# Earlier preparation of the second FFN's block operands on ScalarE and VectorE, a wait between plain steps, and filler matmuls on TensorE in the last mixer tile

A Trainium2 kernel in raw Bass, reviewed for correctness before it was run.

## The reference

~~~python
import jax, jax.numpy as jnp
from jax import lax
import numpy as np
D_MODEL = 1024
BATCH = 1
SEQ = 512
DEPTH = 1
HEAD_DIM = 64
N_HEADS_SB = 8
N_HEADS_FOX = 8
D_SB = N_HEADS_SB * HEAD_DIM
D_FOX = N_HEADS_FOX * HEAD_DIM
D_MIX = D_SB + D_FOX
D_IN = 3 * D_SB + 3 * D_FOX + N_HEADS_FOX
D_FF = 2816
D_PLE = 256
BLOCK_Q = 128
EPS = 1e-6
FFN_RES_WEIGHT = 0.5
FORGET_BIAS_INIT = 3.0
kernel_name = "hybrid_stickbreak_fox_macaron_block"
def rms_norm(x, g):
    xf = x.astype(jnp.float32)
    y = xf * lax.rsqrt(jnp.mean(xf * xf, axis=-1, keepdims=True) + EPS)
    return (y * g.astype(jnp.float32)).astype(x.dtype)
def swiglu(h, w_gate, w_up, w_down):
    return (jax.nn.silu(h @ w_gate) * (h @ w_up)) @ w_down
def split_heads(t, n_heads):
    b, s, _ = t.shape
    return t.reshape(b, s, n_heads, HEAD_DIM).transpose(0, 2, 1, 3)
def merge_heads(t):
    b, h, s, d = t.shape
    return t.transpose(0, 2, 1, 3).reshape(b, s, h * d)
def stick_breaking_block(q_blk, k_pre, v_pre, q_start):
    n_q = q_blk.shape[2]
    n_k = k_pre.shape[2]
    z = jnp.einsum('bhqd,bhkd->bhqk', q_blk.astype(jnp.float32), k_pre.astype(jnp.float32)) * (HEAD_DIM ** -0.5)
    t_idx = q_start + jnp.arange(n_q)[:, None]
    s_idx = jnp.arange(n_k)[None, :]
    causal = s_idx < t_idx
    log_1m_beta = jnp.where(causal, jax.nn.log_sigmoid(-z), 0.0)
    tail = lax.cumsum(log_1m_beta, axis=3, reverse=True) - log_1m_beta
    a = jnp.where(causal, jnp.exp(jax.nn.log_sigmoid(z) + tail), 0.0)
    return jnp.einsum('bhqk,bhkd->bhqd', a, v_pre.astype(jnp.float32))
def forgetting_block(q_blk, k_pre, v_pre, fcum_q, fcum_k, q_start):
    n_q = q_blk.shape[2]
    n_k = k_pre.shape[2]
    logits = jnp.einsum('bhqd,bhkd->bhqk', q_blk.astype(jnp.float32), k_pre.astype(jnp.float32)) * (HEAD_DIM ** -0.5)
    logits = logits + fcum_q[..., :, None] - fcum_k[..., None, :]
    t_idx = q_start + jnp.arange(n_q)[:, None]
    s_idx = jnp.arange(n_k)[None, :]
    logits = jnp.where(s_idx <= t_idx, logits, -jnp.inf)
    w = jax.nn.softmax(logits, axis=-1)
    return jnp.einsum('bhqk,bhkd->bhqd', w, v_pre.astype(jnp.float32))
def token_mixer(h, w_in, b_forget, sb_group_g, fox_group_g, w_out):
    b, s, _ = h.shape
    proj = h @ w_in
    o = np.cumsum([0, D_SB, D_SB, D_SB, D_FOX, D_FOX, D_FOX, N_HEADS_FOX])
    q_sb = split_heads(proj[..., o[0]:o[1]], N_HEADS_SB)
    k_sb = split_heads(proj[..., o[1]:o[2]], N_HEADS_SB)
    v_sb = split_heads(proj[..., o[2]:o[3]], N_HEADS_SB)
    q_fx = split_heads(proj[..., o[3]:o[4]], N_HEADS_FOX)
    k_fx = split_heads(proj[..., o[4]:o[5]], N_HEADS_FOX)
    v_fx = split_heads(proj[..., o[5]:o[6]], N_HEADS_FOX)
    f_logit = proj[..., o[6]:o[7]].astype(jnp.float32) + b_forget.astype(jnp.float32)
    fcum = lax.cumsum(jax.nn.log_sigmoid(f_logit), axis=1).transpose(0, 2, 1)
    outs_sb, outs_fx = [], []
    for i in range(s // BLOCK_Q):
        s0 = i * BLOCK_Q
        s1 = s0 + BLOCK_Q
        outs_sb.append(stick_breaking_block(q_sb[:, :, s0:s1], k_sb[:, :, :s1], v_sb[:, :, :s1], s0))
        outs_fx.append(forgetting_block(q_fx[:, :, s0:s1], k_fx[:, :, :s1], v_fx[:, :, :s1],
                                        fcum[:, :, s0:s1], fcum[:, :, :s1], s0))
    o_sb = merge_heads(jnp.concatenate(outs_sb, axis=2))
    o_fx = merge_heads(jnp.concatenate(outs_fx, axis=2))
    merged = jnp.concatenate([rms_norm(o_sb, sb_group_g), rms_norm(o_fx, fox_group_g)], axis=-1)
    return merged.astype(h.dtype) @ w_out
def setup_inputs(seed: int = 0) -> dict:
    key = jax.random.key(seed)
    ks = iter(jax.random.split(key, 32))
    def dense(shape, fan_in):
        return jax.random.normal(next(ks), (DEPTH,) + shape, jnp.float32) * (fan_in ** -0.5)
    def gain(dim):
        return 1.0 + 0.02 * jax.random.normal(next(ks), (DEPTH, dim), jnp.float32)
    inp = {}
    inp["x"] = jax.random.normal(next(ks), (BATCH, SEQ, D_MODEL), jnp.float32)
    inp["p"] = jax.random.normal(next(ks), (DEPTH, BATCH, SEQ, D_PLE), jnp.float32)
    inp["ffn1_pre_g"] = gain(D_MODEL)
    inp["ffn1_w_gate"] = dense((D_MODEL, D_FF), D_MODEL)
    inp["ffn1_w_up"] = dense((D_MODEL, D_FF), D_MODEL)
    inp["ffn1_w_down"] = dense((D_FF, D_MODEL), D_FF)
    inp["ffn1_post_g"] = gain(D_MODEL)
    inp["mix_pre_g"] = gain(D_MODEL)
    inp["w_in"] = dense((D_MODEL, D_IN), D_MODEL)
    inp["b_forget"] = FORGET_BIAS_INIT + 0.5 * jax.random.normal(next(ks), (DEPTH, N_HEADS_FOX), jnp.float32)
    inp["sb_group_g"] = gain(D_SB)
    inp["fox_group_g"] = gain(D_FOX)
    inp["w_out"] = dense((D_MIX, D_MODEL), D_MIX)
    inp["mix_post_g"] = gain(D_MODEL)
    inp["ffn2_pre_g"] = gain(D_MODEL)
    inp["ffn2_w_gate"] = dense((D_MODEL, D_FF), D_MODEL)
    inp["ffn2_w_up"] = dense((D_MODEL, D_FF), D_MODEL)
    inp["ffn2_w_down"] = dense((D_FF, D_MODEL), D_FF)
    inp["ffn2_post_g"] = gain(D_MODEL)
    inp["ple_pre_g"] = gain(D_MODEL)
    inp["w_ple_gate"] = dense((D_MODEL, D_MODEL), D_MODEL)
    inp["w_ple_proj"] = dense((D_PLE, D_MODEL), D_PLE)
    inp["ple_post_g"] = gain(D_MODEL)
    return inp
def reference(x, p, ffn1_pre_g, ffn1_w_gate, ffn1_w_up, ffn1_w_down, ffn1_post_g,
              mix_pre_g, w_in, b_forget, sb_group_g, fox_group_g, w_out, mix_post_g,
              ffn2_pre_g, ffn2_w_gate, ffn2_w_up, ffn2_w_down, ffn2_post_g,
              ple_pre_g, w_ple_gate, w_ple_proj, ple_post_g):
    for i in range(DEPTH):
        f1 = swiglu(rms_norm(x, ffn1_pre_g[i]), ffn1_w_gate[i], ffn1_w_up[i], ffn1_w_down[i])
        x = x + FFN_RES_WEIGHT * rms_norm(f1, ffn1_post_g[i])
        m = token_mixer(rms_norm(x, mix_pre_g[i]), w_in[i], b_forget[i],
                        sb_group_g[i], fox_group_g[i], w_out[i])
        x = x + rms_norm(m, mix_post_g[i])
        f2 = swiglu(rms_norm(x, ffn2_pre_g[i]), ffn2_w_gate[i], ffn2_w_up[i], ffn2_w_down[i])
        x = x + FFN_RES_WEIGHT * rms_norm(f2, ffn2_post_g[i])
        gate = jax.nn.sigmoid(rms_norm(x, ple_pre_g[i]) @ w_ple_gate[i])
        e = gate * (p[i] @ w_ple_proj[i])
        x = x + rms_norm(e, ple_post_g[i])
    return x
_drawn_inputs = setup_inputs
def setup_inputs(seed=0):
    import zlib
    import numpy as np
    out = dict(_drawn_inputs(seed))
    spreads = {}
    factors = {'ffn1_pre_g': 3.938,
     'ffn1_post_g': 5.565,
     'mix_pre_g': 3.333,
     'sb_group_g': 23.919,
     'fox_group_g': 24.442,
     'mix_post_g': 12.32,
     'ffn2_pre_g': 24.019,
     'ffn2_post_g': 37.685,
     'ple_pre_g': 33.9,
     'ple_post_g': 24.111}
    for name, (base, spread) in spreads.items():
        noise = np.random.default_rng([zlib.crc32(name.encode()), seed]).standard_normal(out[name].shape)
        drawn = base * np.exp(spread * noise) if base else spread * noise
        out[name] = __import__('jax').numpy.asarray(drawn.astype(out[name].dtype))
    for name, factor in factors.items():
        out[name] = (out[name] * factor).astype(out[name].dtype)
    return out
~~~

## The kernel before

This version passed the check below.

Parts that the change does not touch are left out, as marked.

~~~python
import concourse.bass as bass
from concourse import mybir
from contextlib import ExitStack
P = 128
SEQ = 512
D = 1024
DC = D // P
FF = 2816
FC = FF // P
HEADS = 8
HD = 64
TILES = HEADS // 2
D_PLE = 256
TB = SEQ // P
EPS = 1e-6
MASKED = -1e30
GAINS = [("ffn1_pre_g", 8), ("ffn1_post_g", 8), ("mix_pre_g", 8), ("sb_group_g", 4), ("fox_group_g", 4),
         ("mix_post_g", 8), ("ffn2_pre_g", 8), ("ffn2_post_g", 8), ("ple_pre_g", 8)]
GAIN_AT = {}
GAIN_ROWS = 0
for _name, _rows in GAINS:
    GAIN_AT[_name] = GAIN_ROWS
    GAIN_ROWS += _rows
SLOTS = 4
STEP_UNITS = 8
STEPS = FC // 2
PLAIN = 3
UP_UNITS = PLAIN * STEP_UNITS
FAST = STEPS - PLAIN
BLOCKS = 7
DOWN_UNITS = 2 * FC
TILE_UNITS = 12
PARTS = DC
PAIR_UNITS = 3
OUT_UNITS = PARTS + PAIR_UNITS * (DC // 2)
EARLY = 6
TAIL_STEPS = 2
BODY_STEPS = STEPS - TAIL_STEPS
TAIL_UNITS = 4 * TAIL_STEPS
PLE_UNITS = 20
U_UP = [0, UP_UNITS + DOWN_UNITS + TILES * TILE_UNITS + OUT_UNITS]
U_DOWN = [u + UP_UNITS for u in U_UP]
U_MIX = U_DOWN[0] + DOWN_UNITS
U_OUT = U_MIX + TILES * TILE_UNITS
U_PAIR = U_OUT + PARTS
PAIR_ORDER = [(0, 0), (1, 0), (0, 1), (0, 2), (1, 1), (1, 2), (2, 0), (2, 1), (2, 2), (3, 0), (3, 1), (3, 2)]
UNITS = U_DOWN[1] + DOWN_UNITS
K_G1, K_T1, K_T2, K_T3, K_G2, K_T4, K_U2 = range(BLOCKS)
SUM_T1, SUM_T3, SUM_T2, SUM_T4 = range(1, 5)
BLOCK_SUM = {K_T1: SUM_T1, K_T2: SUM_T2, K_T3: SUM_T3, K_T4: SUM_T4}
RAW_G1, RAW_U1, RAW_U2, RAW_G2 = range(4)
BLOCK_RAW = [RAW_G1, RAW_G1, RAW_G1, RAW_U1, RAW_G2, RAW_G1, RAW_U2]
BLOCK_BANK = [0, 1, 3, 2, 0, 2, 1]
RING = [0, 1, 2, 3, 4, 5, 1, 2, 0, 3, 4, 1, 2, 5]
RING_FREE = [18, 20, 22, 24, 22, 24]
X_SUM = [4, 9, 11, 10, 8, 8, 12]
X_PARTS = 8 + 4 + BLOCKS
# ... lines 58 to 62 left out
ALIAS_ROW = 28
HID_ROWS = [(36, 38), (18, 42)]
def ple_low_row(i):
    return i + (20 if i < 16 else 24)
MIX_PAIRS = [(3, 4), (2, 5), (0, 1)]
MIX_FIRST = [(2, 0), (2, 1), (2, 2), (3, 0), (3, 1), (3, 2), (0, 2), (0, 1), (1, 2), (0, 0), (1, 0), (1, 1)]
MIX_BANK = [0, 1, 7, 4, 6, 5]
Z_AT = {0: (0, 0, 512), 3: (1, 0, 128), 1: (1, 128, 384), 2: (2, 0, 256)}
Z_BANKS = [[0], [3, 1], [2]]
Z_W = [512, 512, 256]
Z_COLS = sum(Z_W)
PART_BANKS = [[(4,), (7, 4), (4,)], [(7,), (4, 0), (1,)]]
PART_AT = [[(0,), (1, 2), (3,)], [(4,), (5, 6), (7,)]]
PART_ROW = [2, 3, 4, 5, 6, 7, 0, 1]
EVICTED = PARTS - 2
T_PART = [2, 5]
BANK4_FREE = {2: 1, 3: 3, 5: 4}
L_AT = {3: (0, 0, 512), 2: (1, 0, 384), 0: (1, 384, 128), 1: (2, 0, 256)}
PROJ_BANK = [5, 6, 7, 4] * 2
GATE_BANK = [5, 6, 7, 4] * 2
XT_BANK = [1, 2, 3, 0] * 2
LAST_COLS = [slice(0, 256), slice(256, 512)]
LAST_BANK = 5
HALVES = [slice(0, 256), slice(256, 512)]
X_PIECES = [(0, 1), (1, 2), (2, 4), (4, 6), (6, 8)]
X_PIECE = [i for i, (first, end) in enumerate(X_PIECES) for _ in range(first, end)]
N_FFN1_PRE, N_FFN1_POST, N_MIX_PRE, N_SB, N_FOX, N_MIX_POST, N_FFN2_PRE, N_FFN2_POST, N_PLE_PRE = range(9)
SQ_AT = [0, 8, 17, 25, 29, 33, 42, 50, 59, 67]
ADD_AT = [0, 7, 12, 19, 23, 27, 32, 39, 44, 51]
SUM_AT = [0, 1, 3, 4, 5, 6, 8, 9, 11, 12]
HALVED = [N_FFN1_POST, N_FFN2_POST]
ORDER = [range(8), [4, 5, 6, 7, 0, 1, 2, 3], range(8), range(8)]
FIRST_THREE = [(0, 0), (0, 1), (1, 0)]
SECOND_AHEAD = [(), (), (0,), (1, 2), (3,), (4,), (5, 6), (7,)]
# ... lines 97 to 102 left out
def build(nc, t, out):
    f32, f32r = mybir.dt.float32, mybir.dt.float32r
    ALU, ACT, AX = mybir.AluOpType, mybir.ActivationFunctionType, mybir.AxisListType.X
    MUL, ADD, SUB, MAX, MIN = ALU.mult, ALU.add, ALU.subtract, ALU.max, ALU.min
    def ds(start, size):
        return bass.ds(start, size)
    with ExitStack() as ctx:
        def sb(name, shape, dt=f32):
            return ctx.enter_context(nc.sbuf_tensor(name, shape, dt))
        def sem(name):
            return ctx.enter_context(nc.semaphore(name))
# ... lines 114 to 141 left out
        def pair(ap):
            return ap.rearrange("p r n -> p (r n)")
        def over_rows(first, count):
            return over[:, first - ALIAS_ROW:first - ALIAS_ROW + count, :]
        xc = [[big[:, 2 * BLOCKS * part + 2 * j:2 * BLOCKS * part + 2 * j + 2, :].rearrange("p r (c n) -> p (r c) n", n=2 * P)
# ... lines 147 to 150 left out
        TOK = [slice(0, 2 * P), slice(2 * P, SEQ)]
# ... lines 152 to 195 left out
        bank = [ctx.enter_context(nc.psum_tensor(f"bank{i}", [P, SEQ], f32)) for i in range(8)]
        Z, O_BANK, G_BANK, L_BANKS, T_BANK = bank[0:3], bank[3], bank[4], [bank[5], bank[6]], bank[7]
        LAST_Y = [bank[7], bank[2]]
        PT_BANKS = [L_BANKS[1], L_BANKS[0], T_BANK]
# ... lines 200 to 245 left out
        def _(sp):
# ... lines 247 to 252 left out
            def load_unit(u, slot, src, k, size=4 * P):
                if not isinstance(u, int) or u >= SLOTS:
                    sp.wait_ge(w_lo, u - SLOTS + 1)
                dst = w_raw[:, slot, 0:size].rearrange("p (k n) -> p k n", k=k)
                sp.dma_start(dst, src).then_inc(raw_loaded[slot], 16)
            def load_fast(f, q, w):
                par = q % 2
# ... lines 260 to 412 left out
        def _(pool):
            n = [0]
            def settle(ins):
                n[0] += 1
                ins.then_inc(zeroed, 1)
            pool.memset(ones[:, :], 1.0).then_inc(consts, 1)
            settle(pool.memset(ident[:, :], 0.0))
            settle(pool.memset(const_in[:, 0, :], 0.0))
# ... lines 421 to 450 left out
        CONSTS, IDENT = 10, 4
# ... lines 452 to 458 left out
        def _(act):
            def split_hi(u, slot, after=None):
                if after is not None:
                    act.wait_ge(w_used, after)
                if isinstance(u, int):
# ... lines 464 to 477 left out
            def squares(n, k, src, c=slice(0, SEQ)):
                if k >= 2:
                    act.wait_ge(added, ADD_AT[n] + max(1, k - 2))
                act.activation(sq[:, k % 2, c], src, ACT.Square).then_inc(squared, 1)
            def factor(n, slot, s_bank, count, half=0, c=slice(0, SEQ)):
                act.wait_ge(summed, SUM_AT[n] + half + 1)
                act.activation(rms[:, slot, c], s_bank[:, c], ACT.Ln, bias=eps_col[:, :], scale=1.0 / count).then_inc(ln_done, 1)
                act.wait_ge(ln_done, SUM_AT[n] + half + 1)
                act.activation(rms[:, slot, c], rms[:, slot, c], ACT.Exp, scale=-0.5).then_inc(rms_ready, 1)
# ... lines 487 to 500 left out
            def block_split_hi(f, q, k):
# ... lines 502 to 512 left out
                act.activation(ring[0][place], raw_set[q % 2][BLOCK_RAW[k]], ACT.Copy).then_inc(block_hi, 1)
            def x_hi(f, j):
                act.wait_ge(x_sum, 12 * f + X_SUM[j])
                act.activation(xc[0][j], x_src[j], ACT.Copy).then_inc(xc_hi, 1)
            def hid_split_hi(f, s, slot):
                act.activation(hid[slot][0], hidden_f[:, ds(2 * s, 2), :], ACT.Copy).then_inc(hid_hi, 1)
            def up(f, pre_bank):
                n = N_FFN1_PRE if f == 0 else N_FFN2_PRE
                def split(u):
                    split_hi(U_UP[f] + u, u % SLOTS, after=U_UP[f] + u - SLOTS + 1)
                def hidden(s):
                    for a in range(2):
                        act.wait_ge(gate_out, 2 * (PLAIN * f + s) + a + 1)
                        act.activation(plain_tmp[a], plain_tmp[a], ACT.Silu).then_inc(silu_done, 1)
                if f == 0:
                    split(10)
                    factor(n, 0, pre_bank, D)
                    split(11)
                    hidden(0)
                    for u in range(12, 20):
                        split(u)
                        for j in {13: (0,), 16: (1,), 17: (2, 3), 18: (4, 5), 19: (6,)}.get(u, ()):
                            x_hi(f, j)
                    hidden(1)
                    split(20)
                    split(21)
                else:
                    split(12)
                    factor(n, 0, pre_bank, D)
                    split(13)
                    split(14)
                    x_hi(f, 0)
                    split(15)
                    hidden(0)
                    for u in range(16, 20):
                        split(u)
                        for j in {17: (1,), 18: (2, 3), 19: (4, 5)}.get(u, ()):
                            x_hi(f, j)
                    hidden(1)
                    split(20)
                    x_hi(f, 6)
                    split(21)
                block_split_hi(f, 0, K_G1)
                split(22)
                split(23)
                block_split_hi(f, 0, K_T1)
                block_split_hi(f, 0, K_T2)
                for q in range(FAST):
                    par, at = q % 2, FAST * f + q
                    last = q == FAST - 1
                    used = BLOCKS * at
                    block_split_hi(f, q, K_T3)
                    if q == 0:
                        hidden(2)
                    else:
                        act.wait_ge(gate2_done, at)
                        act.activation(sil[1 - par][:, 1, :], sil[1 - par][:, 1, :], ACT.Silu).then_inc(silu2_done, 1)
                    block_split_hi(f, q, K_G2)
                    act.wait_ge(block_used, used + K_G1 + 1)
                    if q >= 2:
                        act.wait_ge(fast_h, at - 1)
                    elif q == 1:
                        act.wait_ge(h_f, 2 * PLAIN * (f + 1))
                    act.activation(sil[par][:, 0, :], bank[4 * (1 - par)][:, :], ACT.Copy).then_inc(g1_copied, 1)
                    block_split_hi(f, q, K_T4)
                    block_split_hi(f, q, K_U2)
                    if not last:
                        block_split_hi(f, q + 1, K_G1)
                        block_split_hi(f, q + 1, K_T1)
                    else:
                        act.wait_ge(block_lo, BLOCKS * (FAST * f + FAST - 1))
                        act.wait_ge(h_f, 2 * PLAIN * f + 2)
                        hid_split_hi(f, 0, 0)
                        for i in range(2):
# ... lines 587 to 590 left out
                    act.activation(sil[par][:, 0, :], bank[4 * (1 - par)][:, :], ACT.Silu).then_inc(silu1_done, 1)
                    if not last:
                        block_split_hi(f, q + 1, K_T2)
                act.wait_ge(gate2_done, FAST * (f + 1))
# ... lines 595 to 669 left out
            def softplus(hd):
                for b in range(3):
                    e = el[:, 512 * b:512 * b + Z_W[b]]
                    act.wait_ge(z_done, 3 * hd + b + 1)
                    act.activation(e, Z[b][:, 0:Z_W[b]], ACT.Abs).then_inc(absz, 1)
                    act.wait_ge(absz, 3 * hd + b + 1)
                    act.activation(e, e, ACT.Exp, scale=-1.0).then_inc(exp_z, 1)
                    act.wait_ge(exp_z, 3 * hd + b + 1)
                    act.activation(e, e, ACT.Ln, bias=1.0).then_inc(lnz, 1)
                for b in range(3):
                    c = slice(512 * b, 512 * b + Z_W[b])
                    act.wait_ge(sp_full, 3 * hd + b + 1)
                    act.activation(sp_r[0][:, c], spf[:, c], ACT.Copy).then_inc(sp_hi, 1)
            def mixer_start():
# ... lines 684 to 711 left out
                ahead(U_MIX, 0, TILE_UNITS, 11)
            def mixer_tile(j, more):
                for hh in range(2):
                    hd = 2 * j + hh
# ... lines 716 to 745 left out
                    for b in range(3):
                        c = slice(512 * b, 512 * b + Z_W[b])
                        act.activation(el[:, c], Z[b][:, 0:Z_W[b]], ACT.Exp).then_inc(a_exp, 1)
                        act.wait_ge(a_exp, 3 * hd + b + 2)
                        act.activation(sp_r[0][:, c], el[:, c], ACT.Copy).then_inc(a_hi, 1)
# ... lines 751 to 878 left out
            for b in range(TB):
# ... lines 880 to 900 left out
                act.preload_act_table_set("natural_log_exp_and_others")
                if not last:
                    square(2 * b)
                    square(2 * b + 1)
# ... lines 905 to 909 left out
        def _(dve):
# ... lines 911 to 996 left out
            def make_t4(f, q):
                dve.wait_ge(block_lo, BLOCKS * (FAST * f + q) + K_G2 + 1)
                add_block(f, q, RAW_G1, RAW_G2, RAW_G2)
            def x_part(f, i):
                at = 12 * f
                if i < DC:
# ... lines 1003 to 1009 left out
                    dve.tensor_tensor(xs[K_T3], xn[:, 0:4, TOK[0]], xn[:, 0:4, TOK[1]], SUB).then_inc(x_sum, 1)
                elif i == DC + 2:
                    dve.wait_ge(x_sum, at + DC + 1)
                    dve.tensor_tensor(xs[K_T2], xs[K_T1], xn[:, 0:4, TOK[0]], ADD).then_inc(x_sum, 1)
                elif i == DC + 3:
                    dve.wait_ge(x_sum, at + DC + 3)
                    dve.tensor_tensor(xs[K_U2], xs[K_T2], xn[:, 4:8, TOK[0]], SUB).then_inc(x_sum, 1)
                else:
                    j = i - DC - 4
                    dve.wait_ge(xc_hi, BLOCKS * f + j + 1)
                    dve.tensor_tensor(xc[1][j], x_src[j], plain(xc[0][j]), SUB).then_inc(xc_lo, 1)
            def hid_split_lo(f, s, slot):
                dve.wait_ge(hid_hi, STEPS * f + 1 + s)
                dve.tensor_tensor(hid[slot][1], hidden_f[:, ds(2 * s, 2), :], plain(hid[slot][0]), SUB).then_inc(hid_lo, 1)
            def up(f):
                n = N_FFN1_PRE if f == 0 else N_FFN2_PRE
                def split(u):
                    lo_of(U_UP[f] + u + 1, u % SLOTS)
                def plain_out(s):
                    banks = bank[4 * (s % 2):4 * (s % 2) + 4]
                    done = U_UP[f] + STEP_UNITS + STEP_UNITS * s
                    if s == 0 and f == 1:
                        done += 4
                    dve.wait_ge(w_used, done)
                    for a in range(2):
                        dve.tensor_tensor(plain_tmp[a], banks[a][:, :], rms[:, 0, :], MUL).then_inc(gate_out, 1)
                    for a in range(2):
                        dve.scalar_tensor_tensor(plain_tmp[2 + a], banks[2 + a][:, :], -1.0, rms[:, 0, :], MUL, MUL)\
                           .then_inc(up_out, 1)
                    for a in range(2):
                        at = 2 * (PLAIN * f + s) + a + 1
                        dve.wait_ge(silu_done, at)
                        dve.wait_ge(up_out, at)
                        dve.tensor_tensor(hidden_f[:, 2 * s + a, :], plain_tmp[a], plain_tmp[2 + a], MUL).then_inc(h_f, 1)
                if f == 0:
                    split(10)
                    split(11)
                    dve.wait_ge(rms_ready, SUM_AT[n] + 1)
                    dve.wait_ge(const_hi, 1)
                    x_part(f, 0)
                    x_part(f, 1)
                    plain_out(0)
                    for u in range(12, 20):
                        split(u)
                        for i in range(2):
                            x_part(f, 2 * (u - 11) + i)
                    plain_out(1)
                    split(20)
                    x_part(f, 18)
                    split(21)
                else:
                    for u in range(12, 16):
                        split(u)
                        if u == 12:
                            dve.wait_ge(rms_ready, SUM_AT[n] + 1)
                        for i in range(2):
                            x_part(f, 2 * (u - 12) + i)
                    plain_out(0)
                    for u in range(16, 20):
                        split(u)
                        for i in range(2):
                            x_part(f, 2 * (u - 12) + i)
                    plain_out(1)
                    split(20)
                    x_part(f, 16)
                    x_part(f, 17)
                    split(21)
                    x_part(f, 18)
                block_split_lo(f, 0, K_G1)
                make_t1(f, 0)
                split(22)
                make_t3(f, 0)
                split(23)
                block_split_lo(f, 0, K_T1)
                make_t2(f, 0)
                block_split_lo(f, 0, K_T2)
                def tokens(ap):
                    return ap.rearrange("p t (a n) -> p t a n", a=2)
                def up1(q):
                    at, banks = FAST * f + q, bank[4 * (1 - q % 2):4 * (1 - q % 2) + 4]
                    dve.wait_ge(block_used, BLOCKS * at + K_U2 + 1)
                    dve.wait_ge(gate2_done, at + 1)
                    u = nup[q % 2][:, 0, :]
                    dve.tensor_tensor(u, banks[1][:, :], u, ADD).then_inc(up1_done, 1)
                def fast_hidden(q):
                    at = FAST * f + q
                    dve.wait_ge(silu1_done, at + 1)
                    dve.wait_ge(silu2_done, at + 1)
                    dve.wait_ge(up1_done, at + 1)
                    s = PLAIN + q
                    out = hidden_f[:, 2 * s:2 * s + 2, :].rearrange("p a (t n) -> p t a n", t=2)
                    dve.tensor_tensor(out, tokens(sil[q % 2]), tokens(nup[q % 2]), MUL).then_inc(fast_h, 1)
                for q in range(FAST):
# ... lines 1103 to 1120 left out
                    dve.tensor_tensor(u, sil[q % 2][:, 0, :], banks[3][:, :], SUB).then_inc(u_done, 1)
                    if not last:
                        block_split_lo(f, q + 1, K_G1)
                    else:
# ... lines 1125 to 1129 left out
                    dve.tensor_tensor(up2, banks[1][:, :], up2, ADD).then_inc(up2_done, 1)
                    if not last:
                        make_t1(f, q + 1)
                        make_t3(f, q + 1)
# ... lines 1134 to 1139 left out
                    dve.tensor_tensor(sil[q % 2][:, 1, :], banks[2][:, :], u, ADD).then_inc(gate2_done, 1)
                    if not last:
                        block_split_lo(f, q + 1, K_T2)
                up1(FAST - 1)
# ... lines 1144 to 1204 left out
            def softplus(hd, b):
                c = slice(512 * b, 512 * b + Z_W[b])
                dve.wait_ge(lnz, 3 * hd + b + 1)
                dve.scalar_tensor_tensor(spf[:, c], Z[b][:, 0:Z_W[b]], 0.0, el[:, c], MAX, ADD).then_inc(sp_full, 1)
            def softplus_lo(hd):
                for b in range(3):
                    c = slice(512 * b, 512 * b + Z_W[b])
                    dve.wait_ge(sp_hi, 3 * hd + b + 1)
                    dve.tensor_tensor(sp_r[1][:, c], spf[:, c], plain(sp_r[0][:, c]), SUB).then_inc(sp_lo, 1)
            def mixer_start():
# ... lines 1215 to 1254 left out
                ahead(U_MIX, 0, TILE_UNITS, 11)
            def mixer_tile(j, more):
                for hh in range(2):
                    hd = 2 * j + hh
# ... lines 1259 to 1275 left out
                    def softmax_max(b):
                        lb, at, w = L_AT[b]
                        dve.reduce_max(stat[:, 0, b:b + 1], L_BANKS[lb % 2][:, at:at + w], AX, negate=True).then_inc(neg_max, 1)
                    project_out(0)
                    dve.wait_ge(l_done, 3 * hd + 1)
# ... lines 1281 to 1345 left out
                    else:
# ... lines 1347 to 1350 left out
                        out_lo(0, "sb_group_g")
                        if not more:
                            for r in PART_AT[1][1] + PART_AT[1][2]:
                                ahead(U_OUT, 0, 0, r)
                        unit(5)
                        out_sum(1)
                        if more:
                            for b in range(3):
                                softplus(hd + 1, b)
# ... lines 1360 to 1392 left out
            with dve.Fori(0, TILES - 1) as j:
                mixer_tile(j, True)
            mixer_tile(TILES - 1, False)
            for i in range(DC // 2):
                base = U_PAIR + PAIR_UNITS * i
# ... lines 1398 to 1417 left out
                for a in range(2):
                    split = 2 * i + a == DC - 1
                    if a == 0:
                        dve.wait_ge(fox_done, i + 1)
                    elif not split:
                        dve.wait_ge(w_used, pair_unit(i, 2) + 1)
                    for h, c in enumerate(HALVES if split else (slice(0, SEQ),)):
# ... lines 1425 to 1491 left out
        def _(pe):
            def product(dst, w_hi_ap, w_lo_ap, m_hi, m_lo, start, stop):
                pe.matmul(dst, w_hi_ap, m_hi, start=start, stop=False, skip_group_check=True)
                pe.matmul(dst, w_lo_ap, m_hi, start=False, stop=False, skip_group_check=True)
                return pe.matmul(dst, w_hi_ap, m_lo, start=False, stop=stop, skip_group_check=True)
            def blocks(dst, slot, col, m_hi, m_lo, start, stop):
                return product(dst, w_slot(0, slot, col), w_slot(1, slot, col), m_hi, m_lo, start, stop)
            def first_blocks(stage, dsts, slot, cols):
                k = ORDER[stage][0]
                for h, c in enumerate(HALVES if stage else (slice(0, SEQ),)):
                    at = 9 * stage + h if stage else 1
                    if not stage:
                        pe.wait_ge(w_hi, 1)
                    pe.wait_ge(xg_hi, at)
                    for dst, col in zip(dsts, cols):
                        pe.matmul(dst[:, c], w_slot(0, slot, col), xg[:, 0, k, c], start=h == 0, stop=False, skip_group_check=True)
                    if not stage:
                        pe.wait_ge(w_lo, 1)
                    for dst, col in zip(dsts, cols):
                        pe.matmul(dst[:, c], w_slot(1, slot, col), xg[:, 0, k, c], start=False, stop=False, skip_group_check=True)
                    pe.wait_ge(xg_lo, at)
                    for dst, col in zip(dsts, cols):
                        pe.matmul(dst[:, c], w_slot(0, slot, col), xg[:, 1, k, c], start=False, stop=False, skip_group_check=True)
            def keep_busy(count, dst):
                for _ in range(count):
                    pe.matmul(dst[:, 0:P], ones[:, :], ones[:, :], start=True, stop=True)
            def sum_rows(n, s_bank, slot=0):
                pe.wait_ge(added, ADD_AT[n + 1])
                pe.matmul(s_bank[:, :], ones[:, :], acc[:, slot, :], start=True, stop=True).then_inc(summed, 1)
            def sum_halves(n, banks):
                pe.wait_ge(added, ADD_AT[n + 1])
                for h, c in enumerate(HALVES):
                    pe.matmul(banks[h][:, c], ones[:, :], acc[:, 0, c], start=True, stop=False, skip_group_check=True)
                if n == N_MIX_POST:
                    pe.wait_ge(squared, SQ_AT[n] + 7)
                    for h, c in enumerate(HALVES):
                        pe.matmul(banks[h][:, c], ones[:, :], sq[:, 0, c], start=False, stop=False, skip_group_check=True)
                for h, c in enumerate(HALVES):
                    if n == N_MIX_POST:
                        pe.wait_ge(squared, SQ_AT[n] + 8 + h)
                        rest = sq
                    else:
                        pe.wait_ge(last_two, 2 * HALVED.index(n) + h + 1)
                        rest = acc
                    pe.matmul(banks[h][:, c], ones[:, :], rest[:, 1, c], start=False, stop=True,
                              skip_group_check=True).then_inc(summed, 1)
            def up(f, stage):
                n = N_FFN1_PRE if f == 0 else N_FFN2_PRE
                def step(s, st, number):
                    for q in range(4):
                        for kind in range(2):
# ... lines 1543 to 1547 left out
                            if number >= 2 and q == 0:
                                pe.wait_ge(up_out, 2 * PLAIN * f + 2 * s - 2)
                            for kk in range(2):
                                k = 2 * q + kk
# ... lines 1552 to 1600 left out
            def fast_step(f, q):
                at, banks = FAST * f + q, bank[4 * (1 - q % 2):4 * (1 - q % 2) + 4]
                for k in range(BLOCKS):
# ... lines 1604 to 1606 left out
                    if k == 0 and q < 2:
                        pe.wait_ge(up_out, 2 * (PLAIN * f + 2 + q))
                    if k == 0 and q >= 2:
                        pe.wait_ge(fast_h, at - 1)
# ... lines 1611 to 1625 left out
            def down(f):
                n = N_FFN1_POST if f == 0 else N_FFN2_POST
                def unit(u, slot, chunk, half, start=False, stop=False, static=0):
                    pe.wait_ge(w_lo, u + 1)
                    step, c = chunk
# ... lines 1631 to 1673 left out
            def mixer_start():
                started = set()
                pe.wait_ge(y_copied, 4)
                def mix(j, kk):
# ... lines 1678 to 1686 left out
                    for cc in range(2):
                        c = MIX_PAIRS[cp][cc]
                        if c not in started:
                            started.add(c)
                            if MIX_BANK[c] in (4, 7):
# ... lines 1692 to 1701 left out
                for j in range(3, TILE_UNITS):
# ... lines 1703 to 1706 left out
                    if j == 8:
                        pe.wait_ge(xg_lo, x_at(1, DC - 1))
                        pe.wait_ge(wf_lo, 1)
                        for k in range(DC):
                            for part in range(2):
                                last = pe.matmul(bank[3][:, :], wf_cols[:, k, :], xg[:, part, k, :], start=k == 0 and part == 0,
                                                 stop=k == DC - 1 and part == 1, skip_group_check=True)
                        last.then_inc(f_done, 1)
                first_scores(0, 0)
                pe.wait_ge(f4_ready, 1)
            def first_scores(tile, hh):
# ... lines 1718 to 1720 left out
                for b in range(3):
                    for c in Z_BANKS[b]:
                        _, at, w = Z_AT[c]
                        dst = Z[b][:, at:at + w]
                        for k in (k_twice, k_low):
                            pe.matmul(dst, k[hh][:, c * P:(c + 1) * P], q_both[hh][:, c * P:SEQ],
                                      start=at == 0 and k is k_twice, stop=False, skip_group_check=True)
                    masked = P * len(Z_BANKS[b])
                    pe.matmul(Z[b][:, 0:masked], ident_r, mask_sb[:, 0:masked], start=False, stop=True,
                              skip_group_check=True).then_inc(z_done, 1)
            def v_transpose(kind):
                c, b = ((2, T_BANK), (5, O_BANK))[kind]
# ... lines 1733 to 1735 left out
            def mixer_tile(j, more):
                for hh in range(2):
                    hd = 2 * j + hh
                    def project(g, halves=(0, 1)):
                        if not more:
                            return
                        for kh in halves:
# ... lines 1743 to 1751 left out
                    def parts(x):
                        if more:
                            return
                        for r, b in zip(PART_AT[hh][x], PART_BANKS[hh][x]):
# ... lines 1756 to 1769 left out
                    def logits(b):
                        lb, at, w = L_AT[b]
                        lbank = L_BANKS[lb % 2]
                        dst = lbank[:, at:at + w]
                        pe.matmul(dst, qf_both[hh][:, b * P:(b + 1) * P], kf_twice[hh][:, 0:w], start=at == 0, stop=False,
                                  skip_group_check=True)
                        last = pe.matmul(dst, q_aug[hh][:, b * P:(b + 1) * P], k_aug[hh][:, 0:w], start=False, stop=False,
                                         skip_group_check=True)
                        if b == 2:
                            return last
                        first = 2 * P if b == 0 else at + b * P
                        return pe.matmul(lbank[:, first:at + (b + 1) * P], ident_r, mask_fx[:, 0:at + (b + 1) * P - first],
                                         start=False, stop=True, skip_group_check=True)
                    def first_logits():
                        pe.wait_ge(first_v, 2)
                        pe.wait_ge(qk_lo, 8 * j + 6 + 2 * hh)
                        pe.wait_ge(fx_doubled[hh], 64 * j + 64)
                        logits(3).then_inc(l_done, 1)
                        logits(2)
                        logits(0).then_inc(l_done, 1)
                    if not more:
                        first_logits()
                    project(0)
                    parts(0)
                    if more:
                        first_logits()
                    if hh == 0:
                        pe.wait_ge(hold_ready, 6 * j + 4)
                        pe.wait_ge(o_added, 2 * hd + 1)
                        v_transpose(0)
                        v_transpose(1)
                    pe.wait_ge(sp_lo, 3 * hd + 3)
                    for c in range(TB):
                        b, at, w = Z_AT[c]
                        for jc in range(c, TB):
                            jb, jat, jw = Z_AT[jc]
                            off = at + (jc - c) * P
                            lhs = tri_r if jc == c else full_r
                            for part in range(2):
                                last = pe.matmul(Z[b][:, off:off + jw], lhs, sp_r[part][:, 512 * jb + jat:512 * jb + jat + jw],
                                                 start=False, stop=(jc == TB - 1 and part == 1), skip_group_check=True)
                    last.then_inc(tri_done, 1)
                    pe.wait_ge(p_exp, 4 * hd + 1)
                    logits(1).then_inc(l_done, 1)
                    project(1)
                    parts(1)
                    def weigh(kind, a):
                        for c in range(TB):
                            b, at, w = Z_AT[c]
                            first = 512 * b + at
                            v = v_cols[kind][:, (2 * c + hh) * P:(2 * c + hh + 1) * P]
                            for part in range(2):
                                last = pe.matmul(O_BANK[:, c * P:SEQ], v, a[part][:, first:first + w], start=c == 0 and part == 0,
                                                 stop=c == TB - 1 and part == 1, skip_group_check=True)
                        last.then_inc(o_done, 1)
                    pe.wait_ge(a_lo, 3 * hd + 3)
# ... lines 1826 to 1830 left out
                    for b in range(3):
                        tbank = PT_BANKS[b]
                        if tbank is T_BANK and not more:
                            pe.wait_ge(part_lo, T_PART[hh])
                        for c in Z_BANKS[b]:
# ... lines 1836 to 1848 left out
                    weigh(1, pt_r)
                    if hh == 1 and more:
                        first_scores(j + 1, 0)
            pe.wait_ge(consts, 1)
# ... lines 1853 to 1859 left out
            with pe.Fori(0, TILES - 1) as j:
                mixer_tile(j, True)
            mixer_tile(TILES - 1, False)
            def first_halves(i):
                banks = bank[4 * (i % 2):4 * (i % 2) + 4]
# ... lines 1865 to 1870 left out
                for a in range(2):
                    if i:
                        pe.wait_ge(part_lo, EVICTED)
                        for part in range(2):
                            pe.matmul(banks[a][:, :], ident_r, xg[:, part, 2 * i + a, :], start=part == 0, stop=False,
                                      skip_group_check=True)
                    last = blocks(banks[a][:, :], u % SLOTS, P * a, oT[0][:, TILES - 1, :], oT[1][:, TILES - 1, :],
                                  False, True)
                last.then_inc(w_used, 1)
            def second_halves(i):
# ... lines 1881 to 1904 left out
                for q in range(2):
# ... lines 1906 to 1914 left out
                    if i == 0 and q == 0:
                        pe.wait_ge(added, ADD_AT[N_FOX + 1])
                        pe.matmul(bank[6][:, :], ones[:, :], acc[:, 0, :], start=True, stop=True).then_inc(summed, 1)
                        pe.matmul(bank[7][:, :], ones[:, :], acc[:, 1, :], start=True, stop=True).then_inc(summed, 1)
            first_halves(0)
            first_halves(1)
# ... lines 1921 to 1945 left out
            for k in range(DC):
# ... lines 1947 to 1952 left out
                if k == 6:
                    pe.wait_ge(added, ADD_AT[N_PLE_PRE + 1])
                    for b in range(TB):
                        last = pe.matmul(bank[0][:, b:b + 1], acc[:, 0, b * P:(b + 1) * P], ones[:, 0:1], start=True, stop=True)
                    last.then_inc(summed, 1)
            for r in range(4):
# ... lines 1959 to 1961 left out
            for r in range(4, 8):
                pe.wait_ge(sig_done, r - 3)
                for c in LAST_COLS if r == 2 * TB - 1 else (slice(0, SEQ),):
                    if c.start:
                        pe.wait_ge(sig_done, 5)
                    for k in range(DC):
                        gate(r, k, c)
                for x in {5: (4, 5), 7: (6, 7)}.get(r, ()):
                    pe.wait_ge(out_ready, x - 3)
                    x_transpose(x)
NAMES = ["ffn1_w_gate", "ffn1_w_up", "ffn1_w_down", "w_in", "b_forget", "w_out", "ffn2_w_gate", "ffn2_w_up", "ffn2_w_down",
         "w_ple_gate", "w_ple_proj", "ple_post_g"]
def kernel(**inputs):
# ... lines 1975 to 1983 left out
    for name, array in laid_out.items():
        arrays[f"in_{name}"] = np.ascontiguousarray(array)
        tensors[name] = nc.dram_tensor(f"in_{name}", arrays[f"in_{name}"].shape, mybir.dt.float32, kind="ExternalInput").ap()
    out = nc.dram_tensor("out_x", (1, SEQ, D), mybir.dt.float32, kind="ExternalOutput").ap()
# ... lines 1988 to 1991 left out
~~~

## The change

In the second FFN, the normalised activations, their block sums and most of the high and low halves of those are made earlier, the activations and sums all ahead of the first plain outputs, so that the fast blocks find their operands ready. Because the sums no longer sit between two plain outputs, `plain_out` gets its own wait on `h_f` before it reuses `plain_tmp`. In the last mixer tile, TensorE has an idle stretch between the softplus and its low halves. Twelve matmuls of `ones` into unused columns of `Z[2]` fill it and keep the PE clock up.

~~~diff
--- before.py
+++ after.py
@@ -542,16 +542,16 @@
                     split(13)
                     split(14)
                     x_hi(f, 0)
                     split(15)
+                    x_hi(f, 1)
                     hidden(0)
                     for u in range(16, 20):
                         split(u)
-                        for j in {17: (1,), 18: (2, 3), 19: (4, 5)}.get(u, ()):
+                        for j in {16: (2,), 17: (3,), 18: (4, 5), 19: (6,)}.get(u, ()):
                             x_hi(f, j)
                     hidden(1)
                     split(20)
-                    x_hi(f, 6)
                     split(21)
                 block_split_hi(f, 0, K_G1)
                 split(22)
                 split(23)
@@ -1030,8 +1030,10 @@
                     done = U_UP[f] + STEP_UNITS + STEP_UNITS * s
                     if s == 0 and f == 1:
                         done += 4
                     dve.wait_ge(w_used, done)
+                    if s:
+                        dve.wait_ge(h_f, 2 * (PLAIN * f + s))
                     for a in range(2):
                         dve.tensor_tensor(plain_tmp[a], banks[a][:, :], rms[:, 0, :], MUL).then_inc(gate_out, 1)
                     for a in range(2):
                         dve.scalar_tensor_tensor(plain_tmp[2 + a], banks[2 + a][:, :], -1.0, rms[:, 0, :], MUL, MUL)\
@@ -1061,18 +1063,22 @@
                     for u in range(12, 16):
                         split(u)
                         if u == 12:
                             dve.wait_ge(rms_ready, SUM_AT[n] + 1)
-                        for i in range(2):
-                            x_part(f, 2 * (u - 12) + i)
+                        for i in range(3):
+                            x_part(f, 3 * (u - 12) + i)
                     plain_out(0)
-                    for u in range(16, 20):
-                        split(u)
-                        for i in range(2):
-                            x_part(f, 2 * (u - 12) + i)
+                    split(16)
+                    x_part(f, 12)
+                    split(17)
+                    x_part(f, 13)
+                    x_part(f, 14)
+                    split(18)
+                    x_part(f, 15)
+                    split(19)
+                    x_part(f, 16)
                     plain_out(1)
                     split(20)
-                    x_part(f, 16)
                     x_part(f, 17)
                     split(21)
                     x_part(f, 18)
                 block_split_lo(f, 0, K_G1)
@@ -1514,8 +1520,11 @@
                         pe.matmul(dst[:, c], w_slot(0, slot, col), xg[:, 1, k, c], start=False, stop=False, skip_group_check=True)
             def keep_busy(count, dst):
                 for _ in range(count):
                     pe.matmul(dst[:, 0:P], ones[:, :], ones[:, :], start=True, stop=True)
+            def keep_warm(count, dst):
+                for _ in range(count):
+                    pe.matmul(dst, ones[:, :], ones[:, :], start=False, stop=False, skip_group_check=True)
             def sum_rows(n, s_bank, slot=0):
                 pe.wait_ge(added, ADD_AT[n + 1])
                 pe.matmul(s_bank[:, :], ones[:, :], acc[:, slot, :], start=True, stop=True).then_inc(summed, 1)
             def sum_halves(n, banks):
@@ -1797,8 +1806,11 @@
                         pe.wait_ge(hold_ready, 6 * j + 4)
                         pe.wait_ge(o_added, 2 * hd + 1)
                         v_transpose(0)
                         v_transpose(1)
+                    if not more and hh == 0:
+                        pe.wait_ge(sp_full, 3 * hd + 3)
+                        keep_warm(12, Z[2][:, Z_W[2]:Z_W[2] + P])
                     pe.wait_ge(sp_lo, 3 * hd + 3)
                     for c in range(TB):
                         b, at, w = Z_AT[c]
                         for jc in range(c, TB):
~~~

## The check

The check is the build for the chip, then a run in the instruction-level simulator with its race detector on. The run must end, and the outputs must be finite and agree with the reference within bounds. The ways it can end:

A. it passes
B. a data race: two accesses to the same memory (SBUF, PSUM or DRAM) that nothing orders, a PSUM bank conflict among them
C. a semaphore race: a wait that different increments can meet, or an increment or clear that is not ordered with a wait and can change what the wait sees
D. deadlock or hang: instructions wait on each other for ever, whether the build finds the cycle, the simulator stops, or the run times out
E. NaN or inf turns up in an output or on the way
F. wrong values: finite, but they differ from the reference by more than the check allows
G. a read of memory that was never written or still holds another tile's data, or an access out of bounds
H. the build refuses the kernel: no space, an operand or instruction that the hardware rules do not allow, or a check of the builder such as low-precision accumulation
I. the chip stops the program with an error

## The review, before the run

**`keep_warm` in bank 2 (riskiest).** The target is `Z[2][:, 256:384]`, since `Z_W[2]` is 256. All visible reads of `Z[2]` stop at column 256.
- Bank collision: ScalarE reads bank 2 in `ACT.Abs`, and VectorE reads it in `softplus`, which increments `sp_full`. The last tile has `j = 3`, so with `hh == 0` `hd` is 6 and the wait is for 21. That is the third increment of head 6, after 18 for heads 0 to 5. VectorE's read waited on `lnz`, which follows `exp_z` and `absz`, so ScalarE's read is covered too.
- The next reader of bank 2 is the `a_exp` activation, after the triangular matmuls that end in `tri_done`. Those follow `keep_warm` on the same queue.
- Other users: `PART_BANKS` names 4, 7, 0 and 1; logits use 5 and 6; transposes use 7, 3, 5 and 6. None is bank 2.
- Written bits: `start=True` clears the bits of the whole bank (the Trainium skill, "PSUM — Partial Sum Buffer"), which would spoil the scores still to be accumulated. `keep_warm` uses `start=False`, so columns 0:256 keep their bits and data. Columns 256:384 were cleared by `first_scores`, so the first filler overwrites and the rest add, reaching 1536 at most from that start. Head 7's `first_scores` clears the bank again.
- Group state: `skip_group_check=True` is set, and the mixer already leaves unstopped columns this way in `logits`.
- Operands: `ones` against `ones` into 128 columns is the same form as `keep_busy`.
- Deadlock: `sp_lo` of the same head is the very next PE wait and already needs `sp_full`, so the new wait adds no cycle.

**`h_f` wait.** `h_f` rises by 2 per plain step and by 6 per FFN. For `f = 1`, `s = 1` waits for 8 and `s = 2` for 10, both reached by VectorE's own earlier instructions. For `f = 0` the values are 2 and 4. The wait is needed: parts 10 and 11 carried self-waits on `x_sum` between two `plain_out` calls, and they now run before `plain_out(0)`. It orders the reuse of `plain_tmp`.

**Order of the x parts, f = 1.** VectorE runs 0–11 in threes after splits 12–15, then 12, then 13 and 14, then 15, 16, 17, 18. That is 19 parts, each once, in order. ScalarE runs `x_hi` 0 to 6, each once, in order, so `xc_hi` counts still name the right block.

**Cross waits.**
- `x_hi(0)` needs 4 sums: part 3, after split 13.
- `x_hi(1)` needs 9: part 8, after split 14. ScalarE issued split 14 before `x_hi(0)`.
- `hidden(0)` comes after `x_hi(1)`, and part 8 precedes `plain_out(0)`, so neither engine waits in a circle.
- `x_hi(2)`, `x_hi(3)` and `x_hi(6)` need 11, 10 and 12, all done before `plain_out(0)`.
- Parts 12–16 need `x_hi(0)` to `x_hi(4)`, all issued before `hidden(1)`. ScalarE's splits 16–19 need `w_used` up to base+16, which PE can reach with splits through 15.

**Buffers written earlier.** `xc` takes rows 0–27 of `big`, and its earlier users belong to the mixer or the first FFN. Part 8 follows split 14, whose high half waited for `w_used` base+11, so older PE work is complete. What PE still reads is `xg` and weight slots. `xn` and `xs` cannot share those, because PE needs them through unit 23 while `xn` and `xs` are live. Parts of `xs` and `xn` already live across `plain_out(1)`, so those parts do not share `plain_tmp`. `factor`'s wait on `ln_done` closes older ScalarE reads before `x_hi`.

**Same-engine reads.** Each low part reads `x_src[j]` after `xc_hi`, and ScalarE raised that only after the matching `x_sum`. Arithmetic is unchanged.

**Least trust.** The elided allocation of `xs` and the elided waits of part 8: an alias released only by `plain_out(0)` would be a race. The lifetimes above leave little room for one.

A 88%, B 5%, C 1%, D 2%, E 1%, F 1%, G 1%, H 1%, I 0%.

Forecast: A

## The result

The version passed the check. It also gave the right result on a Trainium2 chip.

## An earlier try

An earlier version of this change failed with a data race:

~~~text
PsumBankConflict: PSUM bank conflict (core 0): Activation READ(bank2) and the earlier PE WRITE(bank2) both use PSUM bank 2, partitions 0-31, and nothing orders them: the earlier instruction is PE instruction #3257 and engine Activation is only synchronized with PE instructions through #3229. Two engines may not access one 2048-byte PSUM bank within the same 32-partition quadrant at the same time, reads included and whether or not their bytes overlap (here partitions 0-127 on PE and 0-127 on Activation): the bank is one single-ported RAM per partition and the hardware does not arbitrate. On trn2 the NEFF runs to completion and NRT reports TRAINIUM_NC_ERROR_TYPE_PSUM_COLLISION (NRT_EXEC_COMPLETED_WITH_ERR, code 1004), a colliding read can return corrupted data and a colliding Activation or DVE write is mostly dropped; measured for every pairing of a PE write, an Activation read or write and a DVE read or write in one block, clean across quadrants and across banks. Order the two with a semaphore wait, or put them on different banks. (neuron-cc's scheduler fences such pairs, in a pass concourse does not run; Tile serializes the accesses to each PSUM bank.)
[cut]
~~~

From that version to this one:

~~~diff
--- before.py
+++ after.py
@@ -1025,18 +1025,20 @@
                 n = N_FFN1_PRE if f == 0 else N_FFN2_PRE
                 def split(u):
                     lo_of(U_UP[f] + u + 1, u % SLOTS)
                 def plain_out(s):
                     banks = bank[4 * (s % 2):4 * (s % 2) + 4]
                     done = U_UP[f] + STEP_UNITS + STEP_UNITS * s
                     if s == 0 and f == 1:
                         done += 4
                     dve.wait_ge(w_used, done)
+                    if s:
+                        dve.wait_ge(h_f, 2 * (PLAIN * f + s))
                     for a in range(2):
                         dve.tensor_tensor(plain_tmp[a], banks[a][:, :], rms[:, 0, :], MUL).then_inc(gate_out, 1)
                     for a in range(2):
                         dve.scalar_tensor_tensor(plain_tmp[2 + a], banks[2 + a][:, :], -1.0, rms[:, 0, :], MUL, MUL)\
                            .then_inc(up_out, 1)
                     for a in range(2):
                         at = 2 * (PLAIN * f + s) + a + 1
                         dve.wait_ge(silu_done, at)
                         dve.wait_ge(up_out, at)
@@ -1800,19 +1802,20 @@
                     parts(0)
                     if more:
                         first_logits()
                     if hh == 0:
                         pe.wait_ge(hold_ready, 6 * j + 4)
                         pe.wait_ge(o_added, 2 * hd + 1)
                         v_transpose(0)
                         v_transpose(1)
                     if not more and hh == 0:
-                        keep_warm(18, Z[2][:, Z_W[2]:Z_W[2] + P])
+                        pe.wait_ge(sp_full, 3 * hd + 3)
+                        keep_warm(12, Z[2][:, Z_W[2]:Z_W[2] + P])
                     pe.wait_ge(sp_lo, 3 * hd + 3)
                     for c in range(TB):
                         b, at, w = Z_AT[c]
                         for jc in range(c, TB):
                             jb, jat, jw = Z_AT[jc]
                             off = at + (jc - c) * P
                             lhs = tri_r if jc == c else full_r
                             for part in range(2):
                                 last = pe.matmul(Z[b][:, off:off + jw], lhs, sp_r[part][:, 512 * jb + jat:512 * jb + jat + jw],
~~~

## Which parts matter

Each of these was run through the same check:

- the change without its part at lines 546 to 546 (from `hidden(0)`) of the kernel before: deadlocked ("DeadlockException: Deadlock detected! / simulate(): machine quiescent with 43 timeline(s) still parked — deadlock: /   core 0 I-10650: parked on SemWait { wait: SyncWait { sync_type: semaphore, id: 96, ant_name: Some("barrier_Pool_Activation_PE_DVE_SP_gather"), wait_mode: sem_ge_imm, wait_value: Some(4), wait_reg: None }, receive_overhead_ns: 8 }")
- the change without its part at lines 1034 to 1034 (from `for a in range(2):`) of the kernel before: failed with a data race ("RaceCondition: Single-core race (core 0) / WRITE(over_49) without proper synchronization with prior op READ(over_49) which is DVE instruction #785, but this WRITE is only synchronized with DVE instructions through #784. / Prior Instruction I-4132 : DVE TensorTensor wait:S[up_out]>=7 out=[dt.float32@scratch_set:[[11264, 128], [1, 512]]] in=[dt.float32@over_49_set+6144:[[8192, 128], [1, 512]], dt.float32@over_49_set+7168:[[8192, 128], [1, 512]]] op=AluOpType.mult  update:S[h_full]++1")
- the change without its part at lines 1518 to 1801 (from `def sum_rows(n, s_bank, slot=0):`) of the kernel before: passed the check

## Why

**Filler in bank 2.** `keep_warm` writes `Z[2][:, Z_W[2]:Z_W[2] + P]`, columns 256 to 383. Every mixer read of `Z[2]` shown stops at column 256, so no mixer value shown depends on them. A PSUM conflict goes by bank and quadrant, though, not by bytes.

The call runs only in `mixer_tile(TILES - 1, False)` with `hh == 0`, so `hd` is 6. `pe.wait_ge(sp_full, 3 * hd + 3)` waits for 21: 18 from heads 0 to 5, then three from head 6. The third comes from VectorE's read of `Z[2]`, which had waited for `lnz`. That follows ScalarE's `ACT.Abs` read of the same bank through `absz` and `exp_z`. Both early readers are therefore done before the first filler matmul. The next ScalarE read, the `a_exp` activation, comes after the triangular matmuls that end in `tri_done`; its own wait is in left-out lines.

The earlier try bears this out. It had 18 fillers, no `sp_full` wait and no `h_f` wait, and it failed with `Activation READ(bank2)` against `PE WRITE(bank2)`. The message does not name the activation. By the code it is most likely the `Abs` of head 6, whose own wait is on `z_done`, raised before the filler. A wait for `3 * hd + 2` would leave block 2 uncovered (not run).

**Written bits.** `keep_warm` uses `start=False`, unlike `keep_busy`. The Trainium skill, "PSUM — Partial Sum Buffer", says a starting matmul clears the bits of the whole bank on the quadrants written. With `start=True` the first triangular matmul into that bank would overwrite the scores instead of adding (not run).

**Reuse of `plain_tmp`.** In the kernel before, parts 8 to 15 of the second FFN ran between `plain_out(0)` and `plain_out(1)`. Part 10 waits for `x_sum` raised by VectorE's own later work, and so also ordered the reads of `plain_tmp`. Now parts 0 to 11 run before `plain_out(0)`, and that accidental order is gone.

`dve.wait_ge(h_f, 2 * (PLAIN * f + s))` replaces it: 8 for `f = 1`, `s = 1`. Without this wait the run failed on `over_49`. The prior reader waits for `up_out` at 7, which is `2 * (3 * 1 + 0) + 0 + 1`: the first hidden product of `plain_out(0)` in the second FFN. The earlier try lacked this wait too; its printed report shows only the bank conflict.

**Count of `x_hi`.** ScalarE must issue all seven. Without the added `x_hi(f, 1)` the run deadlocked. By count, its last `x_hi`, number 6 after `split(19)`, leaves `xc_hi` at 7 + 6 = 13. VectorE's `x_part(f, 18)`, after `split(21)`, needs 14, and nothing later raises it. The printed message shows only a parked barrier, so this place rests on the count. In the full change, `x_hi(1)` needs `x_sum` at 12 + 9 = 21, the ninth sum of this FFN, from part 8, which precedes `plain_out(0)`, so no circle forms.

**Not settled.** The version without the filler and its wait also passed, so the filler carries no value. No run shown tells whether it saves time. Buffer aliases and waits in left-out lines cannot be checked in the code shown; the passing run and the result on the chip vouch for them.

## On a chip

The version also gave the right result on a Trainium2 chip, but nothing shown says whether twelve fillers keep the PE clock up there. The Trainium skill's TensorE page describes the clock by a free-running window of about 3.4 µs, which makes the gain depend on timing. Whether the missing `h_f` wait would do harm on silicon is not shown; the VectorE page measures same-engine reads after writes, not writes after reads.

## The review in hindsight

The forecast was right. Two steps decided it. The first followed `sp_full` at 21 back through `lnz`, `exp_z` and `absz`, so that "ScalarE's read is covered too". The earlier try, which lacked this wait, failed with a conflict on this bank.

The second said "The wait is needed: parts 10 and 11 carried self-waits on `x_sum` between two `plain_out` calls". The run without the `h_f` wait raced on exactly that reuse. The review also counted `x_hi` 0 to 6 "each once", and the run without `x_hi(f, 1)` deadlocked.

The chance for B stayed at 5% because of left-out allocation and waits, which was fair. No real flaw shows.

## What to carry to other kernels

When work is moved out from between two uses of a scratch buffer, look for waits inside it that were ordering the buffer by accident, and put an explicit wait in their place. Before adding filler matmuls to a PSUM bank, check that they are ordered against every other engine's reads and writes of that bank, the earlier ones and the next ones, even when the columns are unused, and check that no filler has `start=True` while the bank holds sums still to be added to. When counted steps are rearranged across two engines, count the increments again against every wait on them, the last one included.
